# A change to a kernel

A Trainium2 kernel in raw Bass. Each change is traced through the code before it is run; then its result is given, and at the end why.

## The inputs

From the reference program:

~~~python
D_MODEL = 1024
BATCH = 1
SEQ = 512
DEPTH = 2
N_A_LAYERS = DEPTH // 2
N_B_LAYERS = DEPTH - N_A_LAYERS
EPS = 1e-6
CHUNK = 128
A_WIDTH = 2 * D_MODEL
A_GROUP_WIDTH = 256
A_GROUPS = A_WIDTH // A_GROUP_WIDTH
HEAD_DIM = 128
DILATED_GROUPS = ((128, 1), (512, 4), (2048, 16))
N_GROUPS = len(DILATED_GROUPS)
Q_HEADS_PER_GROUP = D_MODEL // HEAD_DIM
KV_HEADS_PER_GROUP = 2
Q_PER_KV = Q_HEADS_PER_GROUP // KV_HEADS_PER_GROUP
N_Q_HEADS = N_GROUPS * Q_HEADS_PER_GROUP
N_KV_HEADS = N_GROUPS * KV_HEADS_PER_GROUP
B_WIDTH = Q_HEADS_PER_GROUP * HEAD_DIM
BAND = 128
DEPTH_2 = 1
HEAD_DIM_2 = 64
FOX_HEADS = 8
DIFF_HEADS = 4
FOX_WIDTH = FOX_HEADS * HEAD_DIM_2
DIFF_WIDTH = DIFF_HEADS * 2 * HEAD_DIM_2
MIX_WIDTH = FOX_WIDTH + DIFF_WIDTH
IN_WIDTH = 3 * FOX_WIDTH + FOX_HEADS + 3 * DIFF_WIDTH
D_FF = ((8 * D_MODEL // 3 + 255) // 256) * 256
BLOCK_Q = 128
_drawn_inputs = setup_inputs
def setup_inputs(seed=0):
    out = dict(first_inputs(seed))
    for name, value in second_inputs(seed + 1).items():
        if name != "x":
            out[name + "_2"] = value
    return out
def setup_inputs(seed=0):
    import zlib
    import numpy as np
    out = dict(_drawn_inputs(seed))
    spreads = {}
    factors = {'a_ada_b': 8.0,
     'a_norm_g': 4.894,
     'a_sgu_g': 8.0,
     'a_b_spatial': 8.0,
     'kv_ada_b': 8.0,
     'kv_norm_g': 8.0,
     'k_norm_g': 8.0,
     'b_ada_b': 8.0,
     'b_norm_g': 8.0,
     'b_q_norm_g': 8.0,
     'ln1_g_2': 42.424,
     'ln2_g_2': 42.761,
     'b_f_2': 192.487,
     'fox_qk_g_2': 59.235,
     'diff_qk_g_2': 64.0,
     'diff_lam_2': 3.196,
     'diff_norm_g_2': 200.0}
    for name, (base, spread) in spreads.items():
        noise = np.random.default_rng([zlib.crc32(name.encode()), seed]).standard_normal(out[name].shape)
        drawn = base * np.exp(spread * noise) if base else spread * noise
        out[name] = __import__('jax').numpy.asarray(drawn.astype(out[name].dtype))
    for name, factor in factors.items():
        out[name] = (out[name] * factor).astype(out[name].dtype)
    return out
~~~

## The kernel

This version passes the check below. Parts that the changes do not touch are left out, as marked.

~~~python
import math
import numpy as np
import concourse.bass as bass
from concourse import mybir
from concourse.alu_op_type import AluOpType as ALU
F32 = mybir.dt.float32
F32R = mybir.dt.float32r
ACT = mybir.ActivationFunctionType
AX = mybir.AxisListType.X
P = 128
TOK = 512
TB = TOK // P
DM = 1024
KT = DM // P
# ... lines 15 to 17 left out
GROUPS = 8
QH = DM // P
# ... lines 20 to 26 left out
W_V = 0
W_UZ = W_V + 8
# ... lines 29 to 31 left out
W_OUTB = W_B + 16
W_Q2 = W_OUTB + 4
# ... lines 34 to 56 left out
def constants():
# ... lines 58 to 61 left out
    place = 4 * (n % 32) + n // 32
    apart = place[:, None] - place[None, :]
    d4 = 4 * (i - j)
# ... lines 65 to 71 stand in the diff
    slopes = np.broadcast_to(-np.array(SLOPES_B, np.float32), (P, 24))
    tiles = [ident, causal_t, np.where(d >= 0, d, FAR), np.where(i >= j, 0.0, -FAR), slopes]
    return [np.concatenate(part, axis=1).astype(np.float32) for part in (tiles, blocks)]
# ... lines 75 to 77 left out
NCONST = K_SLOPE + 24
def program(nc, d):
    base = 16512
# ... lines 81 to 99 stand in the diff
    consts = at("consts", [P, NCONST], take(4 * NCONST))
# ... lines 101 to 129 stand in the diff
    sq = [at(f"sq{s}", [P, TOK], T[s]) for s in range(2)]
    sq_first = [at(f"sq_first{s}", [P, TOK], off_h + 2 * KB * s) for s in range(8)]
    c_in = at("c_in", [1, DM], off_h + 16 * KB)
    one_row = at("one_row", [1, P], off_h + 24 * KB)
    idle = at("idle", [P, TOK], T[7], F32R)
    sq_a = [at("sq_a0", [P, TOK], T[2]), at("sq_a1", [P, TOK], T[6])]
    y0 = at("y0", [P, TOK], T[3])
    y0_half = at("y0_half", [P, TOK], T[4])
    sq_sum = at("sq_sum", [P, TOK], T[5])
# ... lines 139 to 145 stand in the diff
    ada_up = [at(f"ada_up{s}", [P, 2, DM], big + 8 * KB * s) for s in range(UP)]
    ada_v = [at(f"ada_v{s}", [P, DM], big + 32 * KB + 4 * KB * s) for s in range(4)]
    x_n = at("x_n", [P, KT, TOK], big + 48 * KB)
    h_full = at("h_full", [P, KT, TOK], big + 48 * KB)
    csil = [at("csil0", [P, DM], big + 68 * KB), at("csil1", [P, DM], T[0])]
    ws_t = at("ws_t", [P, GROUPS, P], big + 64 * KB)
    ada_out = [at(f"ada_out{s}", [P, DM], off) for s, off in enumerate((off_ada, off_ada + 4 * KB, big + 64 * KB, big + 68 * KB))]
    b_sp = at("b_sp", [P, GROUPS, P], off_blocks)
    gelu_u = [at(f"gelu_u{s}", [P, TOK], T[2 + s]) for s in range(2)]
    tanh_z = at("tanh_z", [P, TOK], T[4])
    mixed = [at(f"mixed{s}", [P, TOK], T[5 + s]) for s in range(2)]
    v_stage = [at(f"v_stage{s}", [P, TB, P], T[7 + s]) for s in range(2)]
# ... lines 158 to 182 stand in the diff
    m_lo = at("m_lo", [P, KT, TOK], big + 40 * KB, F32R)
# ... lines 184 to 196 stand in the diff
    gate_min = at("gate_min", [8, TOK], T[7])
    gate_log = at("gate_log", [8, TOK], T[7])
# ... lines 199 to 205 stand in the diff
    gu_hi = at("gu_hi", [P, FF1, TOK], big, F32R)
    gu_lo = at("gu_lo", [P, FF1, TOK], big + 32 * KB, F32R)
    tanh_g = [at(f"tanh_g{s}", [P, TOK], T[2 + s]) for s in range(2)]
    gu = [at(f"gu{s}", [P, TOK], T[4 + s]) for s in range(2)]
    G = [nc.alloc_psum_tensor(f"acc{n}", [P, TOK], F32) for n in range(4)]
    T0 = nc.alloc_psum_tensor("turn0", [P, TOK], F32)
    T1 = nc.alloc_psum_tensor("turn1", [P, TOK], F32)
    NB = nc.alloc_psum_tensor("norm", [P, TOK], F32)
    AD = nc.alloc_psum_tensor("ada", [P, TOK], F32)
    FIRST_KV = (G[2], G[3], T0, T1)
    FIRST_V = ((G[0], T0, G[1], T1), (G[2], AD, G[3], NB))
    def sem(name):
        return nc.alloc_semaphore(name)
    vecs_loaded, ones_ready, consts_loaded, ws_loaded = sem("vecs_loaded"), sem("ones_ready"), sem("consts_loaded"), sem("ws_loaded")
    x_loaded = [sem("x_loaded0"), sem("x_loaded1")]
    small_loaded, blocks_loaded, stored = sem("small_loaded"), sem("blocks_loaded"), sem("stored")
# ... lines 222 to 230 left out
    hi_done, lo_done = sem("hi_done"), sem("lo_done")
# ... lines 232 to 241 left out
    bias_done, bias_ready, pre_normed = sem("bias_done"), sem("bias_ready"), sem("pre_normed")
    v_sums_done, v_stat_dve, v_stat_act = sem("v_sums_done"), sem("v_stat_dve"), sem("v_stat_act")
    v_staged, mix_done, mix_freed = sem("v_staged"), sem("mix_done"), sem("mix_freed")
# ... lines 245 to 251 stand in the diff
    head_out, ybhi_done, yblo_done = sem("head_out"), sem("ybhi_done"), sem("yblo_done")
    wf_zeroed, wfhi_done, wflo_done, fg_done = sem("wf_zeroed"), sem("wfhi_done"), sem("wflo_done"), sem("fg_done")
    fgate_act, fgate_dve, c_turned, c_col_ready = sem("fgate_act"), sem("fgate_dve"), sem("c_turned"), sem("c_col_ready")
# ... lines 255 to 264 left out
        return N_2 + (8, 13, 18, 19)[a]
    UNITS2 = [(kind, qb) for qb in range(TB) for kind in (2, 0, 1)]
# ... lines 267 to 272 stand in the diff
        return tile.rearrange("p (i r) -> p r i", r=4)
    def four(tile):
# ... lines 275 to 278 left out
    TURNS += [[(c, lo) for c in pair for lo in (2 * P, 3 * P)] for pair in ((0, 1), (2, 3))]
    def s_reads(u):
        before = sum(2 if kind == 2 else 1 for kind, qb in UNITS2[:u])
        return before, before % 2
    block = nc.Block()
    with block:
        @block.sync
        def _(sp):
            weights, ada_weights = d["weights"], d["ada"]
            def load(u, par, used=2048):
# ... lines 289 to 291 left out
                sp.dma_start(w_raw[par][:, 0:used], src).then_inc(w_loaded[par], 16)
# ... lines 293 to 350 left out
            sp.dma_start(bf_col[:, :], d["b_f_2"].rearrange("a h -> h a")).then_inc(small_loaded, 16)
            sp.dma_start(wf_raw[:, :, :], d["forget"]).then_inc(small_loaded, 16)
            sp.dma_start(b_sp[:, :, :], d["a_b_spatial"][0].rearrange("g t -> (g t)").partition_broadcast(P)
                         .rearrange("p (g t) -> p g t", g=GROUPS)).then_inc(small_loaded, 16)
# ... lines 355 to 396 left out
        def _(pool):
            def stage(j, par):
                ge(pool, mix_done, j - 1)
                nc.gpsimd.tensor_tensor(v_stage[par][:, :, :], v[:, :, bass.ds(j * P, P)],
                                        v_stat[:, 5, :].unsqueeze(2).broadcast_to([P, TB, P]), ALU.mult).then_inc(v_staged, 1)
# ... lines 402 to 422 left out
            stage(1, 1)
            with pool.Fori(1, AT // 2) as i:
# ... lines 425 to 430 stand in the diff
            sum_squares(2, sq_sum[:, :], lambda m: sq[m % 2][:, :])
            sum_squares(3, sq_sum[:, :], lambda m: sq[m % 2][:, :])
        @block.scalar
        def _(act):
            eps_col = eps_tile[:, :]
            def to_hi(u, par, used=2048):
# ... lines 437 to 443 stand in the diff
                nc.scalar.activation(y0[:, :], total, ACT.Ln, scale=1.0 / count, bias=eps_col).then_inc(ln_done, 1)
                act.wait_ge(ln_done, k + 1)
# ... lines 446 to 450 left out
            def square(src, hi, full, bias=0.0):
# ... lines 452 to 459 left out
            def x_round(i, m, dilate=False):
                act.wait_ge(gs_done, (1, 3, 4)[i])
                if dilate:
                    nc.scalar.activation(four(h_hi[:, m, :]), dilated(x[:, m, :]), ACT.Identity, scale=gscale[:, m:m + 1]).then_inc(xghi_done, 1)
                else:
                    nc.scalar.activation(xg_hi[:, m, :], x[:, m, :], ACT.Identity, scale=gscale[:, m:m + 1]).then_inc(xghi_done, 1)
# ... lines 466 to 478 left out
            for kt in range(KT):
# ... lines 480 to 486 left out
                nc.scalar.activation(h_hi[:, kt, :], h_full[:, kt, :], ACT.Copy).then_inc(hhi_done, 1)
            def v_chunk(u, par, first=False):
                n = 2 * u + par - W_V
                for hb in range(2):
# ... lines 491 to 501 left out
                    for t in range(2 * hb, 2 * hb + 2):
                        act_v = nc.scalar.activation(v_sq[:, t, :], v[:, t, bass.ds(256 * n, 256)], ACT.Square,
                                                     accum_out=v_sums[:, t, bass.ds(n, 1)])
# ... lines 505 to 508 left out
            act.wait_ge(c2_loaded, 16)
            nc.scalar.activation(csil[1][:, :], csil[1][:, :], ACT.Silu).then_inc(csil_ready, 1)
# ... lines 511 to 517 stand in the diff
            act.preload_act_table_set("natural_log_exp_and_others")
            act.wait_ge(v_stat_dve, 1)
            nc.scalar.activation(v_stat[:, 1, :], v_stat[:, 0, :], ACT.Ln, scale=1.0 / AW, bias=eps_col).then_inc(v_stat_act, 1)
            act.wait_ge(v_stat_act, 1)
            nc.scalar.activation(v_stat[:, 2, :], v_stat[:, 1, :], ACT.Exp, scale=-0.5).then_inc(v_stat_act, 1)
            act.wait_ge(v_stat_act, 2)
            nc.scalar.activation(v_stat[:, 3, :], v_stat[:, 2, :], ACT.Square, scale=math.sqrt(0.5 / AW)).then_inc(v_stat_act, 1)
            act.wait_ge(lam_part, 2)
            nc.scalar.activation(lam_two[:, :], lam_two[:, :], ACT.Exp).then_inc(lam_exp, 1)
            def uz_pair(u):
                j = 2 * u - W_UZ
                for par in range(2):
# ... lines 530 to 537 left out
                    nc.scalar.activation(y_hi[:, j + par, :], mixed[par][:, :], ACT.Copy).then_inc(yhi_done, 1)
# ... lines 539 to 543 left out
            act.dma_start(blocks[:, :], d["blocks"]).then_inc(blocks_loaded, 16)
# ... lines 545 to 577 left out
            def head(n, p, mho, attend, project):
# ... lines 579 to 582 left out
                def z_start():
# ... lines 584 to 588 left out
                    nc.scalar.activation(z_b[1 - p][:, :], G[1][:, :], ACT.Copy).then_inc(z_freed, 1)
                def exps(c):
                    act.wait_ge(max_done, 4 * m + c + 1)
                    lo = P if c == 0 else 0
                    nc.scalar.activation(s_b[c][:, lo:256], s_b[c][:, lo:256], ACT.Exp, bias=row_stat[:, 0, 0, c:c + 1],
                                         accum_out=row_stat[:, 0, 1, c:c + 1])
                    nc.scalar.activation(s_b[c][:, 256:TOK], s_b[c][:, 256:TOK], ACT.Exp, bias=row_stat[:, 0, 0, 4 + c:5 + c],
                                         accum_out=row_stat[:, 0, 1, 4 + c:5 + c]).then_inc(exp_done, 1)
                def joint_exp():
                    act.wait_ge(far_ready, m + 1)
                    nc.scalar.activation(row_part[:, :, :], row_far[:, :, :], ACT.Exp).then_inc(far_exp, 1)
                def turn_copy(m, c):
# ... lines 601 to 603 left out
                    nc.scalar.activation(p_t[c % 2][:, 0:width], (T0, T1)[c % 2][:, 0:width], ACT.Copy).then_inc(pt_act, 1)
# ... lines 605 to 639 left out
            def out_round(n, p, mho):
                act.wait_ge(head_out, n - 1)
                nc.scalar.activation(yb_hi[:, mho + 4 * p, :], yb[:, :], ACT.Copy).then_inc(ybhi_done, 1)
# ... lines 643 to 666 left out
            act.wait_ge(acc_freed, 2 * W_Q2 - 15)
            square(pre[2], sq_hi_2, sq[0], w_shift[:, 0:1])
            def head_square(mi, bank):
                k = norm2(0, mi)
                act.wait_ge(mm_done, 2 * W_Q2 + mi + 1)
# ... lines 672 to 674 left out
            nc.scalar.activation(gate_abs[:, :], T0[0:8, :], ACT.Abs, bias=bf_col[:, :]).then_inc(fgate_act, 1)
# ... lines 676 to 683 left out
            def turn2_copy(n):
                act.wait_ge(turn2_done, n + 1)
                width = (UNITS2[n % 12][1] + 1) * P
                nc.scalar.activation(pt_2[n % 3][:, 0:width], T0[:, 0:width], ACT.Copy).then_inc(pt2_done, 1)
            def fox_round(a):
                act.wait_ge(pv2_done, 12 * a + 12)
                nc.scalar.activation(m_hi[:, a, :], AD[:, :], ACT.Copy).then_inc(mhi_done, 1)
# ... lines 691 to 695 left out
            def diff_round(a):
                act.wait_ge(rstd_done, norm_d(a) + 1)
                nc.scalar.activation(m_hi[:, 4 + a, :], d_out[:, :], ACT.Copy).then_inc(mhi_done, 1)
            def spread_load():
                act.wait_ge(cum_stored, 16)
                for kind in range(2):
                    rows = cum_dram.rearrange("(a k) t -> k a t", k=2)[kind]
                    act.dma_start(c_rows[kind][:, :, :], rows.partition_broadcast(P)).then_inc(c_row_loaded, 16)
# ... lines 704 to 768 left out
            def gate_up(u, f, par, first):
# ... lines 770 to 783 left out
                nc.scalar.activation(gu_hi[:, f, :], gu[par][:, :], ACT.Copy).then_inc(guhi_done, 1)
# ... lines 785 to 798 left out
        def _(dve):
            def f32(tile):
                return tile.bitcast(F32)
            def stt(out, in0, scalar, in1, op0, op1, **more):
                return nc.vector.scalar_tensor_tensor(out, in0, scalar, in1, op0, op1, **more)
# ... lines 804 to 811 stand in the diff
            def ada_v_units(u, par):
                for e in range(UNITS_V):
# ... lines 814 to 823 left out
            def add_bias(lo, hi):
                dve.wait_ge(ada_done, hi - FIRST_MODS)
                nc.vector.tensor_tensor(mods[:, lo:hi], mods[:, lo:hi], mod_bias[:, lo:hi], ALU.add).then_inc(mods_ready, 1)
            def gain(e, scale, g, have):
                dve.wait_ge(mods_ready, have)
                dve.wait_ge(hx_done, 8 * e)
                stt(gscale[:, :], mods[:, scale:scale + 8], 1.0, vecs[:, g:g + 8], ALU.add, ALU.mult).then_inc(gs_done, 1)
                dve.wait_ge(gs_done, e)
            def rstd_end(k, total, count, rstd=rstd):
# ... lines 833 to 835 left out
                stt(rstd[:, :], y0_half[:, :], 1.5, y0[:, :], ALU.subtract, ALU.mult, reverse0=True).then_inc(rstd_done, 1)
                dve.wait_ge(rstd_done, k + 1)
            def square_rest(n, hi, full, lo):
                dve.wait_ge(qsq_ready, n)
                nc.vector.tensor_tensor(lo[:, :], full[:, :], f32(hi[:, :]), ALU.subtract).then_inc(qlo_ready, 1)
# ... lines 841 to 846 left out
            def scale_last(k, out):
                dve.wait_ge(newton_done, k + 1)
                stt(out, y0_half[:, :], 1.5, out, ALU.subtract, ALU.mult, reverse0=True).then_inc(rstd_done, 1)
# ... lines 850 to 852 left out
            def h_scale(e, kt):
                ge(dve, hlo_done, 8 * e + kt - 1)
                stt(hx[kt % 2][:, :], x[:, kt, :], gscale[:, kt:kt + 1], x_rstd[:, :], ALU.mult, ALU.mult).then_inc(hx_done, 1)
            def x_norm(k, e, first):
                dve.wait_ge(y0_done, k + 1)
                dve.wait_ge(hlo_done, 8 * e - 1)
                stt(hx[0][:, :], x[:, 0, :], gscale[:, 0:1], y0[:, :], ALU.mult, ALU.mult).then_inc(hx_start, 1)
# ... lines 860 to 863 left out
                stt(hx[0][:, :], y0_half[:, :], 1.5, hx[0][:, :], ALU.subtract, ALU.mult, reverse0=True).then_inc(hx_done, 1)
                stt(x_rstd[:, :], y0_half[:, :], 1.5, y0[:, :], ALU.subtract, ALU.mult, reverse0=True).then_inc(rstd_done, 1)
                dve.wait_ge(rstd_done, k + 1)
            def h_rest(e, kt, shift, dilate, h=(h_hi, h_lo)):
                dve.wait_ge(hhi_done, 8 * e + kt + 1)
                src, hi, lo = hx[kt % 2][:, :], f32(h[0][:, kt, :]), h[1][:, kt, :]
                if dilate:
                    src, hi, lo = dilated(src), four(hi), four(lo)
                stt(lo, src, mods[:, shift + kt:shift + kt + 1], hi, ALU.add, ALU.subtract).then_inc(hlo_done, 1)
# ... lines 873 to 879 left out
            def x_rest(i, m, dilate=False):
                dve.wait_ge(xghi_done, 8 * i + m + 1)
                if dilate:
                    src, hi, lo = dilated(x[:, m, :]), four(f32(h_hi[:, m, :])), four(h_lo[:, m, :])
                else:
                    src, hi, lo = x[:, m, :], f32(xg_hi[:, m, :]), xg_lo[m][:, :]
                stt(lo, src, gscale[:, m:m + 1], hi, ALU.mult, ALU.subtract).then_inc(xglo_done, 1)
            def shift_split(i, shift):
                ge(dve, bias_done, i)
                nc.vector.tensor_scalar(sh_pair[:, :, 0:1], mods[:, shift:shift + 8].unsqueeze(2), 1.0, None, ALU.mult).then_inc(shift_ready, 1)
# ... lines 890 to 892 left out
            def shift_sum(i, n):
                dve.wait_ge(bias_done, i + 1)
                sums = AD[:, 0:2 * n].rearrange("p (h e) -> p h e", e=2)
                nc.vector.tensor_reduce(w_shift[:, 0:n], sums, AX, ALU.add).then_inc(bias_ready, 1)
            def rescale(n, acc, mm, dilate=False):
                dve.wait_ge(mm_done, mm)
                out, rows = pre[n][:, :], x_rstd[:, :]
                if dilate:
                    out, acc, rows = four(out), four(acc), dilated(rows)
                return nc.vector.tensor_tensor(out, acc, rows, ALU.mult).then_inc(acc_freed, 1)
            def update_x(m, acc, gate, mm, n, dilate=False):
                dve.wait_ge(mm_done, mm)
# ... lines 905 to 927 left out
            nc.vector.tensor_scalar(gains[:, 5:6], vecs[:, G_DN:G_DN + 1], 1.0 - LAM_INIT, None, ALU.mult).then_inc(gains_ready, 1)
# ... lines 929 to 936 left out
            for kt in range(KT):
                dve.wait_ge(hhi_done, kt + 1)
                nc.vector.tensor_tensor(h_lo[:, kt, :], h_full[:, kt, :], f32(h_hi[:, kt, :]), ALU.subtract).then_inc(hlo_done, 1)
# ... lines 940 to 944 left out
            tri = consts[:, K_TRI:K_TRI + P].unsqueeze(1).broadcast_to([P, GROUPS, P])
            nc.vector.tensor_tensor(ws_t[:, :, :], ws_t[:, :, :], tri, ALU.mult).then_inc(ws_ready, 1)
            dve.wait_ge(small_loaded, 64)
            for n in range(2):
                stt(lam_prod[:, 64 * n:64 * n + 64], lam_rows[:, 128 * n:128 * n + 64], 1.0,
                    lam_rows[:, 128 * n + 64:128 * n + 128], ALU.mult, ALU.mult, accum_out=lam_two[:, n:n + 1]).then_inc(lam_part, 1)
# ... lines 951 to 957 stand in the diff
            dve.wait_ge(v_sums_done, 2 * GROUPS)
            nc.vector.tensor_reduce(v_stat[:, 0, :], v_sums[:, :, :], AX, ALU.add).then_inc(v_stat_dve, 1)
            dve.wait_ge(v_stat_act, 3)
            dve.wait_ge(v_stat_dve, 1)
            stt(v_stat[:, 4, :], v_stat[:, 0, :], AW * EPS, v_stat[:, 3, :], ALU.add, ALU.mult).then_inc(v_stat_dve, 1)
            dve.wait_ge(v_stat_dve, 2)
            stt(v_stat[:, 5, :], v_stat[:, 4, :], 1.5, v_stat[:, 2, :], ALU.subtract, ALU.mult, reverse0=True).then_inc(v_stat_dve, 1)
            dve.wait_ge(lam_exp, 1)
            stt(neg_lam[:, :], lam_two[:, 1:2], -LAM_INIT, lam_two[:, 0:1], ALU.add, ALU.subtract).then_inc(lam_ready, 1)
            def uz_pair(u, cond):
                jj = 2 * u - W_UZ
                g = u - W_UZ // 2
                for par in range(2):
# ... lines 971 to 980 left out
                    stt(mix, (T0, T1)[par][:, :].rearrange("p (c t) -> p c t", c=TB), vecs[:, bass.ds(j + G_SGU, 1)],
                        b_sp[:, bass.ds(g, 1), :].broadcast_to([P, TB, P]), ALU.mult, ALU.add).then_inc(mix_freed, 1)
# ... lines 983 to 986 left out
                    nc.vector.tensor_tensor(y_lo[:, :, bass.ds(j * P, P)], mix,
                                            f32(y_hi[:, j, :]).rearrange("p (c t) -> p c t", c=TB),
                                            ALU.subtract).then_inc(ylo_done, 1)
# ... lines 990 to 1024 left out
            for half in range(2):
                dve.wait_ge(mm_done, 2 * W_KV + 3 + half)
                nc.vector.tensor_copy(v_turn[:, 2 * half, :], FIRST_KV[2 * half][:, 0:256])
                nc.vector.tensor_copy(v_turn[:, 2 * half + 1, :], FIRST_KV[2 * half + 1][:, 0:256]).then_inc(acc_freed, 1)
# ... lines 1029 to 1061 left out
            dve.wait_ge(blocks_loaded, 16)
# ... lines 1063 to 1065 left out
            def head_rest(n, p, mho):
                dve.wait_ge(ybhi_done, n - 1)
                nc.vector.tensor_tensor(yb_lo[:, mho + 4 * p, :], yb[:, :], f32(yb_hi[:, mho + 4 * p, :]), ALU.subtract).then_inc(yblo_done, 1)
            def head(n, p, mh, mho, attend, project):
# ... lines 1070 to 1087 left out
                def logits(c):
# ... lines 1089 to 1094 left out
                    lo = P if c == 0 else 0
# ... lines 1096 to 1107 left out
                def step(i):
# ... lines 1109 to 1132 left out
                def weigh(side, c):
                    lo, hi = (P if c == 0 else 0, 256) if side == 0 else (256, TOK)
# ... lines 1135 to 1310 left out
            def v2_copy(t, half):
                dve.wait_ge(mm_done, 2 * (W_Q2 + 3 * t) + half + 5)
# ... lines 1313 to 1321 left out
            nc.vector.tensor_copy(c_col[:, :, :], T1[:, 0:32].rearrange("p (t h) -> p t h", t=TB)).then_inc(c_col_ready, 1)
# ... lines 1323 to 1327 left out
            for t in range(1, 5):
# ... lines 1329 to 1331 left out
                for u in range(13):
# ... lines 1333 to 1353 left out
                    if project and u in (3, 5, 7, 9):
                        mi = u // 2 - 1
                        kn, tile = norm2(t, mi), qk[t % 2][mi][:, :]
                        scale_first(kn, tile, G[mi % 2][:, :], gains[:, 1 + mi:2 + mi]).then_inc(acc_freed, 1)
# ... lines 1358 to 1388 left out
            def gate_up_first():
# ... lines 1390 to 1395 left out
                nc.vector.tensor_scalar(pre[0][:, :], pre[0][:, :], w_shift[:, 0:1], 0.5, ALU.add, ALU.mult).then_inc(pre_normed, 1)
# ... lines 1397 to 1400 left out
                stt(gu[0][:, :], pre[1][:, :], w_shift[:, 1:2], tanh_g[0][:, :], ALU.add, ALU.mult).then_inc(pre_normed, 1)
                dve.wait_ge(guhi_done, 1)
                nc.vector.tensor_tensor(gu_lo[:, 0, :], gu[0][:, :], f32(gu_hi[:, 0, :]), ALU.subtract).then_inc(gulo_done, 1)
            def gate_up(u, f, par, first):
# ... lines 1405 to 1412 left out
                nc.vector.tensor_tensor(gu_lo[:, f, :], gu[par][:, :], f32(gu_hi[:, f, :]), ALU.subtract).then_inc(gulo_done, 1)
# ... lines 1414 to 1432 left out
        def _(pe):
            def mm(out, lhsT, rhs, start, stop):
                return nc.tensor.matmul(out, lhsT, rhs, start=start, stop=stop)
# ... lines 1436 to 1442 left out
            def columns(out, par, half, kts, hi, lo_kt, pieces=None):
                n = 256 if kts <= KT else P
                wh = w_hi[par][:, 0:kts * n].rearrange("p (k n) -> p k n", k=kts)
                wl = w_lo[par][:, 0:kts * n].rearrange("p (k n) -> p k n", k=kts)
                for kt in pieces or range(kts):
                    a_hi, a_lo = wh[:, kt, P * half:P * half + P], wl[:, kt, P * half:P * half + P]
                    mm(out, a_hi, hi[:, kt, :], kt == 0, False)
                    mm(out, a_hi, lo_kt(kt), False, False)
                    last = mm(out, a_lo, hi[:, kt, :], False, kt == kts - 1)
# ... lines 1452 to 1460 stand in the diff
                pe.wait_ge(lo_done, 2 * u + par - 1)
            def h_ready(e, kt):
                pe.wait_ge(hlo_done, 8 * e + kt + 1)
            def add_squares(k, norm, sq=sq):
                pe.wait_ge(sq_added, 6 * k + 6)
                pe.wait_ge(newton_done, norm)
                mm(NB[:, :], ones, sq_sum[:, :], True, False)
                pe.wait_ge(sq_ready, 8 * k + 8)
                mm(NB[:, :], ones, sq[1][:, :], False, True).then_inc(sum_done, 1)
            def xg_lo_of(m):
                return xg_lo[m][:, :]
            def shift_bias(i, par, halves):
                pe.wait_ge(shift_ready, 2 * i + 2)
                wh = w_hi[par][:, :].rearrange("p (k n) -> p k n", k=KT)
                wl = w_lo[par][:, :].rearrange("p (k n) -> p k n", k=KT)
# ... lines 1476 to 1500 left out
            for n in range(2):
                mm(G[n][:, :], one_row[:, :], c_in[:, TOK * n:TOK * n + TOK], True, True).then_inc(c_spread_in, 1)
# ... lines 1503 to 1522 left out
            for kt in range(KT):
# ... lines 1524 to 1526 left out
                for par in range(2):
                    for t in range(TB):
                        last = mm(FIRST_V[par][t][:, 0:256], h_full[:, kt, P * t:P * t + P], w_first[par][:, kt, :], kt == 0, kt == KT - 1)
# ... lines 1530 to 1537 stand in the diff
                    mm(out, h_hi[:, kt, s], wl[:, kt, 0:n], False, False)
                for kt in range(KT):
                    h_ready(0, kt)
                    last = mm(out, h_lo[:, kt, s], wh[:, kt, 0:n], False, kt == KT - 1)
                return last
            v_pair(1, True)
            with pe.Fori(2, W_UZ // 2) as u:
                v_pair(u)
            def uz_pair(u):
                jj = 2 * u - W_UZ
                for par in range(2):
                    j = jj + par
                    chunk_ready(u, par)
                    if isinstance(u, int):
                        pe.wait_ge(v_gelu_done, 2 * (W_UZ - 2 + par) + 2)
                    else:
                        pe.wait_ge(acc_freed, 2 * j - 2)
                    for half in range(2):
                        columns(G[2 * par + half][:, :], par, half, KT, h_hi, h_lo_of).then_inc(mm_done, 1)
# ... lines 1557 to 1580 left out
            def sum_squares(k, n, lhs, hi, lo):
# ... lines 1582 to 1584 left out
                mm(NB[:, :], lhs[:, :], lo[:, :], False, True).then_inc(sum_done, 1)
            def k_squares(c, half):
                sum_squares(N_K + 2 * c + half, 2 * c + half + 1, ones_r, sq_hi_k[half], sq_lo_k[half])
            for c in range(NKV // 2):
# ... lines 1589 to 1591 left out
                else:
                    chunk_ready(w // 2, 0)
                    for half in range(2):
# ... lines 1595 to 1601 left out
                        columns(G[half][:, :], 0, half, KT, hk_hi, hk_lo_of, range(split_at, KT)).then_inc(mm_done, 1)
                        if (c, half) == (1, 0):
                            k_squares(0, 1)
                if c == 0:
                    chunk_ready(w // 2, 1)
# ... lines 1607 to 1613 stand in the diff
                if c == 1:
                    k_squares(1, 0)
                chunk_ready(w // 2, 1)
# ... lines 1617 to 1623 stand in the diff
            def head(n, p, attend, project, prior):
                m, q = n - 1, 1 - p
# ... lines 1626 to 1660 left out
                def scores(c):
# ... lines 1662 to 1667 left out
                    for b in (c - 1, c):
                        if b >= 0:
                            lo = P * (b - c + 1)
                            mm(bank[:, lo:lo + P], q_n[q][0][:, s], natural(k_t[:, q, :], b), True, True)
# ... lines 1672 to 1681 stand in the diff
                        pe.wait_ge(pt_act, 4 * m + c - 1)
                    for b, (tile, lo) in enumerate(TURNS[c]):
                        turned = nc.tensor.transpose((T0, T1)[c % 2][:, P * b:P * b + P], s_b[tile][:, lo:lo + P], ident)
# ... lines 1685 to 1736 left out
            def early_output(half, kts, heads):
# ... lines 1738 to 1740 left out
                else:
                    pe.wait_ge(z_freed, QH)
# ... lines 1743 to 1754 left out
            def output(w0, hi, lo_kt, lo_made, rest, early, between=None):
                late = tuple(kt for kt in range(KT) if kt not in early)
                for c, kts in ((1, early), *((0, (kt,)) for kt in rest), (1, late), (2, range(KT)), (3, range(KT))):
                    w = w0 + c
                    chunk_ready(*divmod(w, 2))
                    if c == 0:
                        pe.wait_ge(lo_made, KT - len(rest) + rest.index(kts[0]) + 1)
# ... lines 1762 to 1772 left out
            pe.wait_ge(s_freed, 4 * QH)
# ... lines 1774 to 1779 left out
            pe.wait_ge(acc_freed, 2 * W_Q2 - 16)
# ... lines 1781 to 1806 left out
            def values2(n):
# ... lines 1808 to 1814 left out
                if u == 0:
                    pe.wait_ge(acc_freed, 2 * (W_Q2 + 3 * a) - 10)
# ... lines 1817 to 1950 left out
def layout(inputs):
# ... lines 1952 to 1959 left out
    def span(w, lo, n=256):
# ... lines 1961 to 2002 left out
    rows = [src[name].reshape(-1, P) for name in ("a_norm_g", "kv_norm_g", "b_norm_g", "ln1_g_2", "ln2_g_2", "a_sgu_g",
# ... lines 2004 to 2006 left out
    tiles, blocks = constants()
# ... lines 2008 to 2022 left out
~~~

## The check

Each version is built for the chip and then run in the instruction-level simulator with its race detector on. The run must end, and the outputs must be finite and agree with the reference within bounds. A version can fail by a data race, a semaphore race, a deadlock, NaN or inf, wrong values, a read of memory that it has not written, or a refusal by the build. The simulator fills memory that was never written with NaN and refuses most reads of bytes that still belong to an earlier tile.

## Change 1, to the kernel above

~~~diff
--- before.py
+++ after.py
@@ -65,7 +65,7 @@
     blocks = [np.where(apart <= 0, apart + P, FAR), np.where(apart >= 0, apart, FAR)]
     blocks.append(np.where(d4 >= 0, d4, FAR))
     blocks.append(np.where((d4 >= 0) & (d4 % 16 == 0), d4, FAR))
-    blocks += [(i == 32 * e + j % 32) * 1.0 for e in range(4)]
+    blocks.append((i % 32 == j % 32) * 1.0)
     blocks.append((i // 32 == np.arange(4)[None, :]) * 1.0)
     x = np.arange(TOK)[None, :]
     d = i + TOK - P - x
@@ -81,19 +81,36 @@
     top = [base]
     def at(name, shape, off, dt=F32):
         return nc.alloc_sbuf_tensor_at(name, shape, dt, offset=off)
-    def take(nbytes):
+    def take(nbytes, step=64):
         off = top[0]
-        top[0] += (nbytes + 63) // 64 * 64
+        top[0] += (nbytes + step - 1) // step * step
         return off
+    def place(rest):
+        top[0] += (rest - top[0]) % 256
+        return top[0]
     KB = 1024
     x = at("x", [P, KT, TOK], take(16 * KB))
     off_h = take(32 * KB)
     h_hi = at("h_hi", [P, KT, TOK], off_h, F32R)
     h_lo = at("h_lo", [P, KT, TOK], off_h + 16 * KB, F32R)
     w_raw = [at(f"w_raw{s}", [P, 2048], take(8 * KB)) for s in range(2)]
-    off_whi, off_wlo = [take(8 * KB) for s in range(2)], [take(8 * KB) for s in range(2)]
+    off_whi, off_wlo = [0, 0], [0, 0]
+    v_sums, row_far = at("v_sums", [P, TB, GROUPS], take(128)), at("row_far", [P, 2, 8], take(64))
+    off_whi[0] = place(128)
+    take(8 * KB)
+    v_stat, row_part = at("v_stat", [P, 8, TB], take(128)), at("row_part", [P, 2, 8], take(64))
+    off_whi[1] = place(128)
+    take(8 * KB)
+    row_stat, sh_pair = at("row_stat", [P, 2, 2, 8], take(128)), at("sh_pair", [P, KT, 2], take(64), F32R)
+    off_wlo[0] = place(128)
+    take(8 * KB)
+    c_col, stat2 = at("c_col", [P, TB, 8], take(128)), at("stat2", [P, 3, 2, 2], take(64))
+    off_wlo[1] = place(128)
+    take(8 * KB)
     w_hi = [at(f"w_hi{s}", [P, 2048], off_whi[s], F32R) for s in range(2)]
     w_lo = [at(f"w_lo{s}", [P, 2048], off_wlo[s], F32R) for s in range(2)]
+    wv_hi = [at(f"wv_hi{s}", [P, 2048], off_whi[s] - 64, F32R) for s in range(2)]
+    wv_lo = [at(f"wv_lo{s}", [P, 2048], off_wlo[s] - 64, F32R) for s in range(2)]
     w_first = [at("w_first0", [P, KT, 256], off_whi[1]), at("w_first1", [P, KT, 256], off_wlo[1])]
     off_ada = take(8 * KB)
     ada_raw = [at(f"ada_raw{s}", [P, DM], off_ada + 4 * KB * s) for s in range(2)]
@@ -101,29 +118,21 @@
     vecs = at("vecs", [P, NVEC + NMOD], take(4 * (NVEC + NMOD)))
     mod_bias = vecs[:, NVEC:NVEC + NMOD]
     mods = at("mods", [P, NMOD], take(4 * NMOD))
-    gains = at("gains", [P, 8], take(32))
-    gscale = at("gscale", [P, 8], take(32))
+    gains = at("gains", [P, 8], take(32, 32))
+    gscale = at("gscale", [P, 8], take(32, 32))
     off_rstd = take(2 * KB)
     x_rstd = at("x_rstd", [P, TOK], off_rstd)
-    v_sums = at("v_sums", [P, TB, GROUPS], take(128))
-    v_stat = at("v_stat", [P, 8, TB], take(128))
-    row_stat = at("row_stat", [P, 2, 2, 8], take(128))
     row_spread = at("row_spread", [P, 16, 4], take(256))
-    row_far = at("row_far", [P, 2, 8], take(64))
-    row_part = at("row_part", [P, 2, 8], take(64))
-    row_max, row_sum, row_inv, row_weight = [at(f"row_{name}", [P, 8], take(32)) for name in ("max", "sum", "inv", "weight")]
-    stat2 = at("stat2", [P, 3, 2, 2], take(64))
-    lam_inv = at("lam_inv", [P, 2], take(8))
-    lam_two = at("lam_two", [P, 2], take(8))
-    neg_lam = at("neg_lam", [P, 1], take(4))
-    c_col = at("c_col", [P, TB, 8], take(128))
-    sh_pair = at("sh_pair", [P, KT, 2], take(64), F32R)
-    w_shift = at("w_shift", [P, 2], take(8))
-    bf_col = at("bf_col", [8, 1], take(4))
+    row_max, row_sum, row_inv, row_weight = [at(f"row_{name}", [P, 8], take(32, 32)) for name in ("max", "sum", "inv", "weight")]
+    lam_inv = at("lam_inv", [P, 2], take(8, 32))
+    lam_two = at("lam_two", [P, 2], take(8, 32))
+    neg_lam = at("neg_lam", [P, 1], take(4, 32))
+    w_shift = at("w_shift", [P, 2], take(8, 32))
+    bf_col = at("bf_col", [8, 1], take(4, 32))
     wf_raw = at("wf_raw", [P, KT, 8], take(256))
     ones_r = at("ones_r", [P, P], take(4 * P), F32R)
     half_r = at("half_r", [P, P], take(4 * P), F32R)
-    eps_tile = at("eps_tile", [P, 1], take(4))
+    eps_tile = at("eps_tile", [P, 1], take(4, 32))
     ident, ones = consts[:, K_ID:K_ID + P], ones_r[:, :].bitcast(F32)
     tmp0 = take(18 * KB)
     T = [tmp0 + 2 * KB * s for s in range(9)]
@@ -139,7 +148,8 @@
     rstd = at("rstd", [P, TOK], T[6])
     hx = [at(f"hx{s}", [P, TOK], T[7 + s]) for s in range(2)]
     off_blocks = take(4 * (8 * P + 4))
-    big = top[0]
+    big = place(128)
+    keys, mid, up = big + 64, big + 96, big + 96
     v = at("v", [P, TB, AW], big)
     y_lo = at("y_lo", [P, TB, AW], big, F32R)
     y_hi = at("y_hi", [P, AT, TOK], big + 32 * KB, F32R)
@@ -158,25 +168,26 @@
     v_sq = at("v_sq", [P, TB, 256], T[2])
     k_t = at("k_t", [P, NKV, TOK], big)
     v_b = at("v_b", [P, TB, NKV * P], big + 12 * KB)
-    hk_hi = at("hk_hi", [P, KT, TOK], big + 24 * KB, F32R)
-    hk_lo = at("hk_lo", [P, KT, TOK], big + 40 * KB, F32R)
-    yb_hi = at("yb_hi", [P, QH, TOK], big + 24 * KB, F32R)
-    yb_lo = at("yb_lo", [P, QH, TOK], big + 40 * KB, F32R)
-    q_n = [[at(f"q_n{s}_{n}", [P, TOK], (big + 68 * KB, off_rstd, T[1])[n] if s == 0 else big + (56 + 2 * n) * KB) for n in range(3)]
+    hk_hi = at("hk_hi", [P, KT, TOK], keys + 24 * KB, F32R)
+    hk_lo = at("hk_lo", [P, KT, TOK], keys + 40 * KB, F32R)
+    yb_hi = at("yb_hi", [P, QH, TOK], mid + 24 * KB, F32R)
+    yb_lo = at("yb_lo", [P, QH, TOK], mid + 40 * KB, F32R)
+    q_n = [[at(f"q_n{s}_{n}", [P, TOK], (up + 68 * KB, off_rstd, T[1])[n] if s == 0 else up + (56 + 2 * n) * KB) for n in range(3)]
            for s in range(2)]
     v_turn = at("v_turn", [P, TB, 256], off_ada + 4 * KB)
     s_b = [at(f"s_b{c}", [P, TOK], off_ada + 2 * KB * c) for c in range(4)]
-    p_t = [at(f"p_t{c}", [P, TOK], big + (62 + 2 * c) * KB) for c in range(2)]
+    p_t = [at(f"p_t{c}", [P, TOK], up + (62 + 2 * c) * KB) for c in range(2)]
     z_b = [at("z_b0", [P, TOK], T[2]), at("z_b1", [P, TOK], T[5])]
-    sq_hi_k = [at(f"sq_hi_k{s}", [P, TOK], big + (56 + 2 * s) * KB, F32R) for s in range(2)]
-    sq_lo_k = [at(f"sq_lo_k{s}", [P, TOK], big + (60 + 2 * s) * KB, F32R) for s in range(2)]
-    sq_hi_q, sq_lo_q = at("sq_hi_q", [P, TOK], big + 66 * KB, F32R), at("sq_lo_q", [P, TOK], big + 70 * KB, F32R)
+    sq_hi_k = [at(f"sq_hi_k{s}", [P, TOK], up + (56 + 2 * s) * KB, F32R) for s in range(2)]
+    sq_lo_k = [at(f"sq_lo_k{s}", [P, TOK], up + (60 + 2 * s) * KB, F32R) for s in range(2)]
+    sq_hi_q, sq_lo_q = at("sq_hi_q", [P, TOK], up + 66 * KB, F32R), at("sq_lo_q", [P, TOK], up + 70 * KB, F32R)
     z_t = at("z_t", [P, TOK], T[7])
     yb = at("yb", [P, TOK], T[8])
-    blocks = at("blocks", [P, 8 * P + 4], off_blocks)
+    blocks = at("blocks", [P, 5 * P + 4], off_blocks)
     bias_blocks = blocks[:, 0:4 * P]
-    spread = [blocks[:, P * (4 + e):P * (5 + e)] for e in range(4)]
-    own_quarter = blocks[:, 8 * P:8 * P + 4]
+    spread = blocks[:, 4 * P:5 * P]
+    own_quarter = blocks[:, 5 * P:5 * P + 4]
+    row_apart = at("row_apart", [P, 4, 16], off_blocks + 4 * (5 * P + 8))
     qk = [[at(f"qk{s}_{n}", [P, TOK], big + (4 * s + n) * 2 * KB) for n in range(4)] for s in range(2)]
     v_2 = [at(f"v2{s}", [P, TB, 2 * P], big + (16 + 4 * s) * KB) for s in range(2)]
     m_hi = at("m_hi", [P, KT, TOK], big + 24 * KB, F32R)
@@ -184,13 +195,13 @@
     c_rows = [at(f"c_rows{kind}", [P, 4, TOK], big + (24 + 16 * kind) * KB) for kind in range(2)]
     c_row = [c_rows[n % 2][:, n // 2, :] for n in range(8)]
     cum_dram = nc.dram_tensor("cum_rows", (8, TOK), F32, kind="Internal").ap()
-    sq_hi_2, sq_lo_2 = at("sq_hi_2", [P, TOK], T[2], F32R), at("sq_lo_2", [P, TOK], big + 70 * KB, F32R)
-    s_2 = [at(f"s_2{s}", [P, 2, TOK], off) for s, off in enumerate((big + 56 * KB, big + 60 * KB, off_blocks))]
-    pt_2 = [at(f"pt_2{s}", [P, TOK], big + 64 * KB + 2 * KB * s) for s in range(3)]
+    sq_hi_2, sq_lo_2 = at("sq_hi_2", [P, TOK], T[2], F32R), at("sq_lo_2", [P, TOK], up + 70 * KB, F32R)
+    s_2 = [at(f"s_2{s}", [P, 2, TOK], off) for s, off in enumerate((up + 56 * KB, up + 60 * KB, off_blocks))]
+    pt_2 = [at(f"pt_2{s}", [P, TOK], up + 64 * KB + 2 * KB * s) for s in range(3)]
     lam_rows = at("lam_rows", [P, 256], T[8])
     lam_prod = at("lam_prod", [P, 128], T[8] + KB)
-    wf_hi = at("wf_hi", [P, KT, P], big + 56 * KB, F32R)
-    wf_lo = at("wf_lo", [P, KT, P], big + 60 * KB, F32R)
+    wf_hi = at("wf_hi", [P, KT, P], up + 56 * KB, F32R)
+    wf_lo = at("wf_lo", [P, KT, P], up + 60 * KB, F32R)
     gate_abs = at("gate_abs", [8, TOK], T[5])
     gate_exp = at("gate_exp", [8, TOK], T[5])
     gate_ln = at("gate_ln", [8, TOK], T[5])
@@ -199,7 +210,7 @@
     gate_one = at("gate_one", [8, TOK], off_ada + 6 * KB)
     cum = at("cum", [8, TOK], T[8])
     d_out = at("d_out", [P, TOK], T[7])
-    assert big + 72 * KB <= 229344, big
+    assert up + 72 * KB <= 229344, up
     pre = [at(f"pre{s}", [P, TOK], off_ada + 2 * KB * s) for s in range(3)]
     xg_hi = at("xg_hi", [P, KT, TOK], big, F32R)
     xg_lo = [at(f"xg_lo{m}", [P, TOK], big + (16 + 2 * m if m < 4 else 56 + 2 * m) * KB, F32R) for m in range(KT)]
@@ -245,7 +256,7 @@
     gelu_done, tanh_done, uz_done = sem("gelu_done"), sem("tanh_done"), sem("uz_done")
     y_done, yhi_done, ylo_done = sem("y_done"), sem("yhi_done"), sem("ylo_done")
     qk_done, s_freed, max_done, exp_done = sem("qk_done"), sem("s_freed"), sem("max_done"), sem("exp_done")
-    spread_done, joint_step, far_ready, far_exp = sem("spread_done"), sem("joint_step"), sem("far_ready"), sem("far_exp")
+    apart_done, spread_done, joint_step, far_ready, far_exp = sem("apart_done"), sem("spread_done"), sem("joint_step"), sem("far_ready"), sem("far_exp")
     p_ready, turn_done, v_placed = sem("p_ready"), sem("turn_done"), sem("v_placed")
     pt_act, pv_done = sem("pt_act"), sem("pv_done")
     z_exp, z_freed, z_part = sem("z_exp"), sem("z_freed"), sem("z_part")
@@ -267,6 +278,11 @@
     def ge(eng, semaphore, value):
         if not isinstance(value, int) or value > 0:
             eng.wait_ge(semaphore, value)
+    V_CHUNKS = (*range(2, 8), *(W_Q2 + 3 * t + 2 for t in range(4)))
+    def weights_at(u, par):
+        if isinstance(u, int) and 2 * u + par in V_CHUNKS:
+            return wv_hi[par], wv_lo[par]
+        return w_hi[par], w_lo[par]
     def next_chunk(u, par):
         return (u, 1) if par == 0 else (u + 1, 0)
     def dilated(tile):
@@ -425,6 +441,14 @@
                 for par in range(2):
                     stage(2 * i + par, par)
             sum_squares(1, sq_sum[:, :], lambda m: sq_a[m % 2][:, :])
+            def quarters(m):
+                pool.wait_ge(exp_done, 4 * m + 4)
+                ge(pool, spread_done, m)
+                stats = row_stat[:, 0, :, :].rearrange("p k n -> p (k n)").unsqueeze(1).broadcast_to([P, 4, 16])
+                nc.gpsimd.tensor_tensor(row_apart[:, :, :], stats, own_quarter.unsqueeze(2).broadcast_to([P, 4, 16]), ALU.mult).then_inc(apart_done, 1)
+            pool.wait_ge(blocks_loaded, 16)
+            for m in range(QH):
+                quarters(m)
             pool.wait_ge(pv_done, 4 * QH)
             nc.gpsimd.memset(wf_hi[:, :, :].bitcast(F32), 0.0).then_inc(wf_zeroed, 1)
             nc.gpsimd.memset(wf_lo[:, :, :].bitcast(F32), 0.0).then_inc(wf_zeroed, 1)
@@ -437,7 +461,7 @@
                 act.wait_ge(w_loaded[par], 16 * u)
                 if not (isinstance(u, int) and 2 * u + par == 2):
                     act.wait_ge(mm_done, 4 * u + 2 * par - 2)
-                nc.scalar.activation(w_hi[par][:, 0:used], w_raw[par][:, 0:used], ACT.Copy).then_inc(hi_done, 1)
+                nc.scalar.activation(weights_at(u, par)[0][:, 0:used], w_raw[par][:, 0:used], ACT.Copy).then_inc(hi_done, 1)
             def rstd_start(k, total, count, whole=False):
                 act.wait_ge(sum_done, k + 1)
                 ge(act, rstd_done if whole else newton_done, k)
@@ -511,7 +535,7 @@
             to_hi(2, 0)
             v_chunk(1, 0)
             v_chunk(1, 1)
-            with act.Fori(2, W_UZ // 2) as u:
+            for u in range(2, W_UZ // 2):
                 for par in range(2):
                     to_hi(*next_chunk(u, par))
                     v_chunk(u, par)
@@ -804,8 +828,8 @@
             def to_lo(u, par, used=2048):
                 dve.wait_ge(hi_done, 2 * u + par - 1)
                 ge(dve, lo_done, 2 * u + par - 2)
-                nc.vector.tensor_tensor(w_lo[par][:, 0:used], w_raw[par][:, 0:used], f32(w_hi[par][:, 0:used]), ALU.subtract)\
-                    .then_inc(lo_done, 1)
+                hi, lo = weights_at(u, par)
+                nc.vector.tensor_tensor(lo[:, 0:used], w_raw[par][:, 0:used], f32(hi[:, 0:used]), ALU.subtract).then_inc(lo_done, 1)
             def unit(k, tile, cond):
                 stt(tile[:, :], tile[:, :], 1.0, csil[cond][:, :], ALU.mult, ALU.mult,
                     accum_out=mods[:, bass.ds(k + FIRST_MODS, 1)]).then_inc(ada_done, 1)
@@ -951,7 +975,7 @@
             to_lo(2, 0)
             ada_v_units(1, 0)
             ada_v_units(1, 1)
-            with dve.Fori(2, W_UZ // 2) as u:
+            for u in range(2, W_UZ // 2):
                 for par in range(2):
                     to_lo(*next_chunk(u, par))
                     ada_v_units(u, par)
@@ -1452,9 +1476,9 @@
                 return last
             def h_lo_of(kt):
                 return h_lo[:, kt, :]
-            def rows(out, par, t, lo, n, pieces=range(KT), h=(h_hi, h_lo)):
-                wh = w_hi[par][:, :].rearrange("p (k n) -> p k n", k=KT)
-                wl = w_lo[par][:, :].rearrange("p (k n) -> p k n", k=KT)
+            def rows(out, par, t, lo, n, pieces=range(KT), h=(h_hi, h_lo), w=(wv_hi, wv_lo)):
+                wh = w[0][par][:, :].rearrange("p (k n) -> p k n", k=KT)
+                wl = w[1][par][:, :].rearrange("p (k n) -> p k n", k=KT)
                 s = slice(P * t, P * t + P)
                 return split(out, lambda kt: (h[0][:, kt, s], h[1][:, kt, s], wh[:, kt, lo:lo + n], wl[:, kt, lo:lo + n]), KT, pieces)
             def chunk_ready(u, par):
@@ -1530,8 +1554,8 @@
                         if kt == KT - 1 and t % 2 == 1:
                             last.then_inc(mm_done, 1)
             def rows_late(out, par, t, n):
-                wh = w_hi[par][:, :].rearrange("p (k n) -> p k n", k=KT)
-                wl = w_lo[par][:, :].rearrange("p (k n) -> p k n", k=KT)
+                wh = wv_hi[par][:, :].rearrange("p (k n) -> p k n", k=KT)
+                wl = wv_lo[par][:, :].rearrange("p (k n) -> p k n", k=KT)
                 s = slice(P * t, P * t + P)
                 for kt in range(KT):
                     mm(out, h_hi[:, kt, s], wh[:, kt, 0:n], kt == 0, False)
@@ -1607,7 +1631,7 @@
                     for kt in range(KT):
                         h_ready(1, kt)
                         for t in range(TB):
-                            last = rows(FIRST_KV[t][:, 0:256], 1, t, 0, 256, (kt,), h=(hk_hi, hk_lo))
+                            last = rows(FIRST_KV[t][:, 0:256], 1, t, 0, 256, (kt,), (hk_hi, hk_lo), (w_hi, w_lo))
                             if kt == KT - 1 and t % 2 == 1:
                                 last.then_inc(mm_done, 1)
                     continue
@@ -1617,7 +1641,7 @@
                 for half in range(2):
                     pe.wait_ge(acc_freed, 2 * w + half - 17)
                     for t in range(2):
-                        last = rows(G[2 + half][:, 256 * t:256 * t + 256], 1, 2 * half + t, 0, 256, h=(hk_hi, hk_lo))
+                        last = rows(G[2 + half][:, 256 * t:256 * t + 256], 1, 2 * half + t, 0, 256, range(KT), (hk_hi, hk_lo), (w_hi, w_lo))
                     last.then_inc(mm_done, 1)
                     if half == 0:
                         k_squares(c, 1)
@@ -1672,10 +1696,8 @@
                     mm(bank[:, 256:384], q_n[q][1][:, s], k_t[:, 2 + q, s], True, True)
                     mm(bank[:, 384:512], q_n[q][2][:, s], k_t[:, 4 + q, s], True, True).then_inc(qk_done, 1)
                 def spread_stats():
-                    pe.wait_ge(exp_done, 4 * m + 4)
-                    for e in range(4):
-                        out = mm(T1[:, 16 * e:16 * e + 16], spread[e], row_stat[:, 0, :, :].rearrange("p k n -> p (k n)"), True, True)
-                    out.then_inc(spread_done, 1)
+                    pe.wait_ge(apart_done, m + 1)
+                    mm(T1[:, 0:64], spread, row_apart[:, :, :].rearrange("p c n -> p (c n)"), True, True).then_inc(spread_done, 1)
                 def turn(c):
                     pe.wait_ge(p_ready, 4 * m + c + 1)
                     if c >= 2:
~~~

### Trace

1. The hunks, in order.
- `constants`: four selector blocks become one, `(i % 32 == j % 32)`; `blocks` narrows to `5 * P + 4` columns.
- `take` gains `step`; `place(rest)` pads `top` to `rest` mod 256.
- `v_sums`, `row_far`, `v_stat`, `row_part`, `row_stat`, `sh_pair`, `c_col`, `stat2` move between the weight tiles; new `wv_hi`, `wv_lo` at `off - 64`.
- Small tiles pack at 32 bytes.
- `big = place(128)`; `keys`, `mid`, `up` shift `hk_*` by 64 and `yb_*`, `q_n`, `p_t`, `sq_*`, `s_2`, `pt_2`, `wf_*` by 96; new `row_apart`; new assert.
- New semaphore `apart_done`; `weights_at` picks `wv_*` for `V_CHUNKS`.
- GpSimd gains `quarters(m)`.
- `to_hi`, `to_lo` use `weights_at`; the ScalarE and VectorE loops are unrolled.
- `rows`, `rows_late` read `wv_*`; the KV callers pass `(w_hi, w_lo)`.
- `spread_stats`: one matmul into `T1[:, 0:64]`, waiting on `apart_done`.

2. Weight layout in bytes. Base 16512 is 128 mod 256. After `x`, `h` and `w_raw` (65536), top is 82048. `v_sums` 82048–82176, `row_far` 82176–82240, `place(128)` gives 82304. Does `wv_hi[0]` cover `row_far`? It starts at 82304 − 64 = 82240, exactly where `row_far` ends. `w_hi[0]` ends at 90496, again 128 mod 256, so each later group repeats: 192 bytes of small tiles, 64 of gap, then the tile. The four `wv_*` tiles use only the gap and their own `w_*` bytes. The weight region ends at 82048 + 4 × 8448 = 115840.

3. Total space. `ada` ends at 124032. The old small tiles took 2240 bytes (`gains`, `gscale` 128; three of 128; `row_spread` 256; `row_far`, `row_part` 128; four rows 256; `stat2` and three `lam` 256; `c_col` 128; `sh_pair`, `w_shift`, `bf_col` 192; `wf_raw` 256; eps 64; remainder counted alike on both sides). The savings are 768 bytes moved out and 12 tiles × 32 = 384, together 1152, against 1024 added: net −128 before `place(128)`. That call pads by 0 to 224, and `up` adds 96. The assert needs `up` ≤ 155616, so `big` ≤ 155520, which is 128 mod 256 (607 × 256 + 128). The old `big` was at most 155616, so the new top is at most 155488, and rounding up to 128 mod 256 yields at most 155520. The assert holds for any value of the unprinted `NVEC`, `NMOD`. The figure 2240 was a loose tally; only the difference of 1152 is used.

4. Alignment. The 32-byte steps number twelve, but only two precede `x_rstd` (even), nine precede `wf_raw`, `ones_r`, `half_r` (32 mod 64), and `eps_tile` restores 64 for `tmp0`. The Trainium skill, "SBUF — State Buffer", requires a start at a multiple of the element size, 4 bytes here; 32, 64 and 96 offsets meet it.

5. Writers and readers of `wv_*`. `W_V` = 0, `W_UZ` = 8. Chunks 0 and 1 use `w_first`. Chunks 2–7 are in `V_CHUNKS`. The unrolled loop runs u = 2, 3: `next_chunk` gives (2,1), (3,0), (3,1), (4,0), that is chunks 5, 6, 7, 8. Chunk 8 goes to `w_hi[0]`, which `columns` reads in `uz_pair`. `to_hi(2, 0)` is chunk 4, with an int. TensorE's `v_pair(1, True)` and its `Fori` read `wv_*` for every u through `rows` and `rows_late`, matching chunks 2–7. `to_lo` uses the same selector. For layer 2, chunks `W_Q2 + 3t + 2` match `v2_copy`'s wait `2 * (W_Q2 + 3 * t) + half + 5`, which is 2w + half + 1 with w = `W_Q2 + 3t + 2`. The VectorE loop `for t in range(1, 5)` is Python; the ScalarE caller of `to_hi` for those chunks is left out.

6. Does switching name reorder accesses to a slot? `act.wait_ge(mm_done, 4 * u + 2 * par - 2)` guards the slot whatever name writes it. For chunk 3, u = 1, par = 1: `mm_done` ≥ 4, all four increments of the first-V matmuls, so `w_first[0]` in `off_whi[1]` is free. Chunk 2 skips the wait but touches slot 0 only, which `w_first` does not occupy. `to_lo` follows through `hi_done`.

7. New overlaps in `big`, offsets relative to `big`.
- `hk_hi` starts at 24K+64, above `v_b`'s end at 24K. `hk_lo` ends at 56K+64, below `sq_hi_k` at 56K+96.
- `yb_lo` ends at 56K+96, where `q_n[1][0]` and `wf_hi` start. The `up` tiles keep their mutual spacing.
- `m_lo` ends at 56K, below `s_2[0]`.
- `xg_lo[4..7]` stay at 64K–72K. Newly, `sq_lo_k[1]`, `p_t[0]`, `wf_lo`, `s_2[1]` reach 96 bytes into `xg_lo[4]`; `sq_hi_q` and `pt_2[1]` into `xg_lo[6]`; `q_n[0][0]` and `pt_2[2]` into `xg_lo[7]`.

8. Can `xg_lo` be live with those tiles? `x_rest(i, m)` writes `xg_lo` only when not dilated; the dilated call goes to `h_lo`. The undilated uses start layer 2 and its feed-forward, after the output projections. `xg_lo[4]` at 64K already shared bytes with `p_t[1]` and `pt_2[0]`, which are produced and consumed in the same attention phases as `p_t[0]` and `s_2[1]`; the projection that feeds `x_rest` consumes the end of that attention. The open pair is `wf_lo` with `xg_lo[4]`: `wf_lo` is zeroed after `pool.wait_ge(pv_done, 4 * QH)`, filled, and read by the forget-gate matmul at the start of layer 2, and `xg_lo[4]` is written in that same interval.

9. Testing that pair. `wf_lo` spans 60K+96 to 64K+96: its last 96 bytes are kt = 7, columns 104–127. `xg_lo[4]` spans 64K to 66K, so its first 24 floats alias them. Both would be live if the forget gate takes `xg_hi`/`xg_lo` as moving operand. `x_round` waits `gs_done` ≥ (1, 3, 4)[i], three uses; i = 0 follows layer A's output (dilated for B, or the KV norm), i = 1 and i = 2 fit `ln1_2` and `ln2_2`. The layer-2 start uses `square(pre[2], sq_hi_2, sq[0], w_shift[:, 0:1])`, the `rescale` path that belongs to `xg`. Whether the forget matmul uses `xg` or the normalised `h_hi`/`h_lo` is in lines left out. The gate is read as `Abs` of `T0[0:8, :]` with `bf_col` and no rstd factor, which points to normalised h, and only 8 output partitions are read, so columns 104–127 do not reach the result.

10. Ordering remains even so. The GpSimd `memset` of `wf_lo` writes those 96 bytes; VectorE's `x_rest` later writes `xg_lo[4]`, and TensorE reads it. If the matmul loads all 128 columns of `wf_lo[:, 7, :]`, it reads bytes last written as `xg_lo4`. VectorE must be ordered after the `memset` before filling `wf_lo`, but whether that precedes `x_rest(1, 4)` is left out. The `[P, KT, P]` shape and the zeroing only make sense for a full 128-column stationary operand.

11. `row_apart`. It starts at `off_blocks` + 2592, past `blocks`' end at 2576, and ends at 2848 within 4112. It aliases `b_sp`; `pool.wait_ge(blocks_loaded, 16)` inherits the guard of the DMA that overwrites `b_sp`. For m = 0: `exp_done` ≥ 4, then `apart_done` = 1. For m = 7: `exp_done` ≥ 32, `spread_done` ≥ 7, `apart_done` = 8. The rewrite of `row_stat` follows `spread_done`, hence GpSimd's read. All operands are SBUF, legal for GpSimd.

12. Values. Old: out[j, 16e+n] = stat[32e + j%32, n]. New: the sum over i with i%32 = j%32 of stat[i, n] × (i//32 == c) = stat[32c + j%32, n]. Identical, as long as stats are finite.

13. Weighing. Space and the new spread close on printed lines. The riskiest access is the 96-byte overlap of `wf_lo` with `xg_lo[4]` in one phase. Either the memset is unordered with `x_rest`'s write, or the gate matmul reads bytes rewritten under `xg_lo4`; no printed line separates them. The write conflict would be met first, so a data race is forecast, with a refused read second.

Verdict before the run: it fails with a data race (chance of passing: 42 in 100).

### Result

The version read memory that it had not written, or went out of bounds.

~~~text
RuntimeError: Attempt to read data for sbuf tensor wf_lo_202 (id: 159) accessed memory that's potentially conflicting with
  - xg_lo4_219 (line 83, 
~~~

## Trying a fix

Steps 7 to 10 found this pair. The message, cut after "(line 83,", refuses a read of `wf_lo` over bytes of `xg_lo4`: the first follows `up`, the second still `big`. The repair must restore their common base; moving `xg_lo[4..7]` also clears the `xg_lo[6]` and `xg_lo[7]` overlaps.

~~~diff
--- before.py
+++ after.py
@@ -214,5 +214,5 @@
     pre = [at(f"pre{s}", [P, TOK], off_ada + 2 * KB * s) for s in range(3)]
     xg_hi = at("xg_hi", [P, KT, TOK], big, F32R)
-    xg_lo = [at(f"xg_lo{m}", [P, TOK], big + (16 + 2 * m if m < 4 else 56 + 2 * m) * KB, F32R) for m in range(KT)]
+    xg_lo = [at(f"xg_lo{m}", [P, TOK], big + (16 + 2 * m) * KB if m < 4 else up + (56 + 2 * m) * KB, F32R) for m in range(KT)]
     gu_hi = at("gu_hi", [P, FF1, TOK], big, F32R)
     gu_lo = at("gu_lo", [P, FF1, TOK], big + 32 * KB, F32R)
~~~

`xg_lo[4]` then starts at `up` + 64 KB, exactly where `wf_lo` ends, and `xg_lo[7]` ends at `up` + 72 KB, which the assert already bounds. Against `p_t`, `s_2`, `pt_2` and `sq_lo_2` the old spacing returns, and `gu_lo` only gains distance. The remaining risk is a second fault that the refusal hid, most likely a layer-2 value chunk whose left-out caller picks the other weight tile. That risk is moderate, so a pass is likely. Chance of passing: 83 in 100.

The patched version passed the check.

The pass confirms that the new base closes the refused read and that no second fault was hidden; it was not run on a chip. The try's "must restore their common base" is too strict: any placement that keeps the bytes of tiles in use together apart would serve. The patch cures the fault: the bytes are disjoint again, no wait is added and no part of the change is given up. `xg_lo[5]`, which the try leaves unnamed, is cleared of `p_t[1]` and `pt_2[0]` by the same line. The forecast's value-chunk risk guessed at a left-out caller.

## Why change 1 failed

The deciding rule comes from the check: most reads of bytes that now belong to another tile are refused, and the forget-gate matmul's read is one of them, whichever columns the result uses. Before the change both tiles hung on `big`, and `wf_lo` ended exactly where `xg_lo[4]` began. Likely the write of `xg_lo[4]` falls between the zeroing of `wf_lo` and its read by the forget-gate matmul.

A chip is likely unharmed (not run): the Trainium skill, "TensorE: Matmul & The Clock Gate", gives `lhsT.T @ rhs`, so stationary columns 104–127 feed output partitions 104–127, and the printed reader takes `T0[0:8, :]`. The matmul and the ordering waits are left out.

The trace in hindsight. Steps 7 to 10 found the pair and the 96 bytes. Step 13 went wrong in the ranking: "The write conflict would be met first, so a data race is forecast". Step 10 had recorded that the deciding wait is left out, so the race was only possible. The refused read followed from step 10's own inference, a 128-column read of `wf_lo` when `xg_lo4` is the last writer of the shared bytes; it does not need the two writes to be unordered. No run shows the race, and the patched version cannot have it on this pair, since the bytes are disjoint.

Step 3's items add to 2048, not 2240; the net −128 and the assert stand. Step 4's nine leaves out `gains` and `gscale`: eleven 32-byte tiles precede `wf_raw`, which is also odd, so its 32 mod 64 stands. Step 7 omits `p_t[1]` and `pt_2[0]`, which reach 96 bytes into `xg_lo[5]`. Step 9's guess of "normalised h" is not confirmed by anything printed.

To carry over. When a change shifts some aliased SBUF tiles of a region by a small offset, recompute both ends of each shifted tile against every unshifted tile that is live in the same phase. Where another tile's write lands between a tile's fill and its read, rank the refused read above a race whose waits are not printed.
